# A change to a kernel

A Trainium2 kernel in raw Bass. Each change is traced through the code before it is run; then its result is given, and at the end why.

## The inputs

From the reference program:

~~~python
D_MODEL = 1024
BATCH = 1
SEQ = 512
DEPTH = 1
HEAD_DIM = 128
MIX_WIDTH = D_MODEL
GDN_WIDTH = MIX_WIDTH // 2
RET_WIDTH = MIX_WIDTH - GDN_WIDTH
GDN_HEADS = GDN_WIDTH // HEAD_DIM
RET_HEADS = RET_WIDTH // HEAD_DIM
SHORT_CONV = 4
FFN_CONV = 3
D_FF = ((8 * D_MODEL // 3 + 255) // 256) * 256
CHUNK = 64
RET_ROPE_BASE = 10000.0
EPS = 1e-6
IN_SPLITS = (GDN_WIDTH, GDN_WIDTH, GDN_WIDTH, GDN_WIDTH, GDN_HEADS, GDN_HEADS,
             RET_WIDTH, RET_WIDTH, RET_WIDTH, RET_WIDTH)
IN_COLS = 4 * GDN_WIDTH + 2 * GDN_HEADS + 4 * RET_WIDTH
DEPTH_2 = 2
HEAD_DIM_2 = 64
Q_HEADS = 8
KV_HEADS = 2
GROUP = Q_HEADS // KV_HEADS
ATTN_WIDTH = Q_HEADS * HEAD_DIM_2
KV_WIDTH = KV_HEADS * HEAD_DIM_2
WINDOW = 128
BLOCK = 128
POOL_WIDTH = D_MODEL - ATTN_WIDTH
POOL_WINDOWS = (2, 4, 8, 16)
POOL_GROUPS = len(POOL_WINDOWS)
POOL_GC = POOL_WIDTH // POOL_GROUPS
EVEN_IN = ATTN_WIDTH + 2 * KV_WIDTH + ATTN_WIDTH + POOL_WIDTH + POOL_WIDTH
CONV_WIDTH = D_MODEL
CONV_K = 31
def setup_inputs(seed=0):
    out = dict(first_inputs(seed))
    for name, value in second_inputs(seed + 1).items():
        if name != "x":
            out[name + "_2"] = value
    return out
def setup_inputs(seed=0):
    import zlib
    import numpy as np
    out = dict(_drawn_inputs(seed))
    spreads = {}
    factors = {'gdn_norm_w': 4.504, 'mlp_norm_w': 2.939, 'a_sinks_2': 3.802, 'c_ln_b_2': 4.766}
    for name, (base, spread) in spreads.items():
        noise = np.random.default_rng([zlib.crc32(name.encode()), seed]).standard_normal(out[name].shape)
        drawn = base * np.exp(spread * noise) if base else spread * noise
        out[name] = __import__('jax').numpy.asarray(drawn.astype(out[name].dtype))
    for name, factor in factors.items():
        out[name] = (out[name] * factor).astype(out[name].dtype)
    return out
~~~

## The kernel

This version passes the check below. Parts that the changes do not touch are left out, as marked.

~~~python
import math
from contextlib import ExitStack
import numpy as np
import concourse.bass as bass
from concourse import mybir
P = 128
S = 512
D = 1024
KT = D // P
NB = S // P
H = 4
GW = H * P
IN_COLS = 8 * GW + 2 * H
DFF = 2816
FT = DFF // P
EPS = 1e-6
EXP_SET = 0
LN_EXP_SET = 6
SQRT_SET = 3
SILU_SET = 18
EVEN_IN = 2304
QH = 8
HD2 = 64
CK = 31
NEG = -1e30
SCORE_ORDER = [0, 1, 4, 5, 2, 3, 6, 7]
F32 = mybir.dt.float32
F32R = mybir.dt.float32r
ACT = mybir.ActivationFunctionType
ALU = mybir.AluOpType
AX = mybir.AxisListType
MUL, ADD, SUB = ALU.mult, ALU.add, ALU.subtract
VECS = [("attn_norm_w", 8), ("mlp_norm_w", 8), ("final_norm_w", 8), ("pre0", 8), ("pre1", 8),
        ("post0", 8), ("post1", 8), ("pool_scale", 4), ("dw_b", 8), ("ln_g", 8), ("ln_b", 8),
        ("gdn_norm_w", 1)]
VEC_AT, _n = {}, 0
for _name, _rows in VECS:
    VEC_AT[_name] = _n
    _n += _rows
NVEC = _n
NPAR = 520
U1, U2, U3, U4, U5, U6, U7, U8 = 0, 32, 40, 84, 108, 126, 134, 158
UNITS = 166
M1, M2, M3, M4, M5, M6, M7, M8 = 0, 32, 40, 84, 92, 110, 118, 143
PAIRS = UNITS // 2
FILL = {1: 0, 2: 1, 3: 2, 5: 3, 6: 4, 7: 5, 8: 6}
TAP_PHASES = 4
TAP_STEPS = 8
HEAD = TAP_PHASES * (TAP_STEPS - 1)
GPW = S + HEAD
CONV_AFTER = {2 * k + 4: k for k in range(KT)}
SHIFT_AFTER = 8
SQUARES_AT = {11: (0, 1), 13: (2, 3), 15: (4,), 17: (5,), 19: (6, 7)}
SUMS_AFTER = 20
REST_BANK = [4, 5, 4, 5, 6, 7, 4, 5]
RET_GAP = [21, 22, 23, 24]
ROTATED_AT = {16: (16,), 17: (17,), 18: (18,), 19: (19,), 21: (20,), 22: (21, 22), 23: (23,)}
BK = 8
LEVEL_AT = {21: 2, 22: 3, 23: 4, 24: 5}
FIRST_LEVEL = min(LEVEL_AT.values())
SILU_AT = {3: [0], 4: [1], 5: [2], 6: [3], 7: [4], 8: [5], 9: [6], 10: [7], 11: [8, 9], 12: [10, 11]}
T_AT = min(LEVEL_AT)
QUADS = (U1, U2, U6, U7)
WIDE = (12, U8, U8 + 4)
def unit_half(n):
    for q in QUADS:
        if 0 <= n - 2 * q < 8:
            return q + (n - 2 * q) % 4, (n - 2 * q) // 4
    return n // 2, n % 2
def halves_when_done(u):
    for q in QUADS:
        if 0 <= u - q < 4:
            return 2 * q + 5 + u - q
    for q in WIDE:
        if 0 <= u - q < 4:
            return 2 * q + 8
    return 2 * u + 2
def wide(u):
    return any(0 <= u - q < 4 for q in WIDE)
def split_when_free(p):
    return 4 * p - 2 if 2 * (p - 2) in QUADS else 4 * (p - 1)
def m7(n):
    return M7 + n + (1 if n > SHIFT_AFTER else 0)
def squares_before(st):
    return 8 * (st if st < 3 else st - 1)
def loads_before(p):
    n = 0
    for q in range(p % 2, p + 1, 2):
        n += 0 if q < 2 else 3 if U6 <= 2 * q < U7 else 2
    return n
def build(nc, a, const, out):
    ctx = ExitStack()
    with ctx:
        base = (nc.sbuf_base + 31) // 32 * 32
        def at(name, shape, dt, off):
            return nc.alloc_sbuf_tensor_at(name, shape, dt, offset=base + off)
        def sem(name):
            return ctx.enter_context(nc.semaphore(name))
        RAW = at("raw", [P, 2, KT, 256], F32, 0)
        WH = at("w_hi", [P, 4, 4, P], F32R, 16384)
        WL = at("w_lo", [P, 4, 4, P], F32R, 24576)
        XA = at("x_a", [P, KT, 2, S], F32R, 32768)
        AR = 65536
        G = 204800
        IDENT = at("ident", [P, P], F32, G)
        ONES = at("ones", [P, P], F32, G + 512)
        RSTD = at("rstd", [P, S], F32, G + 1024)
        ACC = at("acc", [P, S], F32, G + 3072)
        PAR = at("params", [P, NPAR], F32, G + 5120)
        VEC = PAR[:, 0:NVEC]
        GCW = PAR[:, 88:136].rearrange("p (i t) -> p i t", i=4)
        MCW = PAR[:, 136:268].rearrange("p (i t) -> p i t", i=3)
        DCW = PAR[:, 272:520].rearrange("p (i t) -> p i t", i=CK)
        RCOL = at("rstd_col", [P, NB], F32, G + 7200)
        CB = at("const_bias", [P, 4], F32, G + 7232)
        KQ = at("kq", [P, H, 2, S], F32, AR)
        V = at("v", [P, H, S], F32, AR + 16384)
        RV = at("ret_v", [P, H, NB, P], F32, AR + 24576)
        XT = at("x_t", [P, KT, S], F32, AR + 16384)
        GT = at("gates", [P, 8, S], F32, AR + 32768)
        M = at("m", [P, NB * H, P], F32, AR + 32768)
        T = at("t", [P, NB * H, P], F32, AR + 40960)
        TT = at("tt", [P, NB * H, P], F32, AR + 49152)
        QKT = at("qkt", [P, NB * H, P], F32, AR + 57344)
        GRAM = at("k_gram", [P, NB * H, P], F32, AR + 57344)
        DIAG = at("k_gram_diagonal", [P, NB * H, P], F32, AR + 65536)
        QSQ = at("q_sq_and_o_sq", [P, H, S], F32, AR + 112640)
        EB = at("eb", [P, NB * H, P], F32, AR + 65536)
        XZ = at("xz", [P, NB, H, P], F32, AR + 73728)
        LB = at("lb", [P, NB * H, P], F32, AR + 73728)
        RR = at("rr", [P, H, S], F32, AR + 73728)
        VB = at("vb", [P, H, P], F32, AR + 81920)
        KD = at("kd", [P, H, P], F32, AR + 86016)
        UU = at("uu", [P, H, P], F32, AR + 90112)
        QD = at("qd", [P, H, P], F32, AR + 92160)
        ST8 = at("state", [P, H, P], F32, AR + 94208)
        CS = at("cos_sin", [P, 2, S], F32, AR + 96256)
        DR = at("ret_decay", [P, H, S], F32, AR + 100352)
        RQ = at("rq", [P, 2, S], F32, AR + 108544)
        RK = at("rk", [P, 2, S], F32, AR + 112640)
        RS = at("ret_s", [P, 2, S], F32, AR + 116736)
        SC = at("scratch", [P, 4, S], F32, AR + 124960)
        MASK = at("masks", [P, 3 * P + 6 * 64], F32, AR + 133152)
        AB = at("ab", [16, S], F32, AR + 136224)
        ABR = at("ab_raw", [P, KT, 8], F32, AR + 138272)
        SM = at("small", [P, 12, 16], F32, G + 7264)
        ABW = at("ab_hi_lo", [P, KT, 16], F32R, AR + 116736)
        ABT = SM[:, 0:2, :].rearrange("p a b -> p (a b)").rearrange("p (c e) -> p c e", e=8)
        UPPER = MASK[:, 0:P]
        LOWER = MASK[:, P:2 * P]
        BLOCK = MASK[:, 2 * P:3 * P]
        EYEB = MASK[:, 3 * P:3 * P + BK]
        BLOCK32 = MASK[:, 3 * P + BK:3 * P + BK + 32]
        DQ = at("blocks_cut", [P, NB * H, 32], F32, AR + 73728)
        DH = at("blocks_half", [P, NB * H, 16], F32, AR + 73728 + 2048)
        DB = at("blocks", [P, NB * H, BK], F32, AR + 73728 + 3072)
        XD = at("blocks_inv", [P, NB * H, BK], F32, AR + 73728 + 4096)
        XS = at("row_spread", [P, NB * H, BK], F32, AR + 73728 + 5120)
        XP = at("row_product", [P, NB * H, BK], F32, AR + 73728 + 6144)
        GG = SM[:, 2, :]
        BETA = SM[:, 3, :]
        RKN = SM[:, 0, :]
        VBETA = SM[:, 1, :]
        KBETA = SM[:, 9, :]
        KSSQ = SM[:, 10, :]
        GC = SM[:, 4, :]
        EGC = SM[:, 5, :]
        BEN = SM[:, 6, :]
        KDC = SM[:, 7, :]
        SPR = SM[:, 8, :]
# ... lines 171 to 231 left out
        raw_in = [sem("raw_in0"), sem("raw_in1")]
        w_hi, w_lo = sem("w_hi_ready"), sem("w_lo_ready")
        half_done = sem("half_done")
# ... lines 235 to 242 left out
        first_in = sem("first_weights_in")
# ... lines 244 to 253 left out
        sp_in, sp_done, gb_ready = sem("softplus_in"), sem("softplus_exp"), sem("g_beta_ready")
        g_copied, kssq_ready, rk_ready = sem("k_gram_copied"), sem("k_ssq_ready"), sem("k_1_over_norm")
        gu_ready, osq_added = sem("gu_ready"), sem("o_and_q_squares_added")
        gc_filled, gc_ready, lb_ready = sem("gc_filled"), sem("gc_ready"), sem("lb_ready")
        gcb_filled, eb_ready, x1_ready = sem("gcb_filled"), sem("eb_ready"), sem("x1_ready")
        dmm_ready, dexp, dt_ready = sem("dmm_ready"), sem("decay_exp"), sem("dt_ready")
        g_filled, m_ready, qk_filled = sem("g_filled"), sem("m_ready"), sem("qk_filled")
        qkt_ready, t2_ready = sem("qkt_ready"), sem("t2_ready")
        blocks_cut = sem("blocks_cut")
        tt_filled, tt_ready = sem("tt_filled"), sem("tt_ready")
        xp_filled, xs_ready = sem("xp_filled"), sem("xs_ready")
        txp_filled, upd_done = sem("txp_filled"), sem("upd_done")
        t_filled, t_taken = sem("t_filled"), sem("t_taken")
        rot_ready = sem("ret_rotated")
        rs_filled, rs_ready = sem("ret_s_filled"), sem("ret_s_ready")
        ro_filled, ro_ready = sem("ret_o_filled"), sem("ret_o_ready")
        rsq_ready, rssq_filled, rr_ready = sem("ret_sq"), sem("ret_ssq_filled"), sem("ret_rstd")
        tok_filled, tokv_ready, tokk_ready = sem("tok_filled"), sem("tok_v_ready"), sem("tok_k_ready")
        ks_filled, vb_corrected = sem("key_state_filled"), sem("values_corrected")
        u_filled, u_ready = sem("u_filled"), sem("u_ready")
        qd_ready = sem("qd_ready")
        so_filled, o_ready, s_ready = sem("so_filled"), sem("gdn_o_ready"), sem("state_ready")
        gate_done, head_gated = sem("gate_silu"), sem("head_gated")
        res_copied = sem("late_residual_copied")
        rv_done = sem("ret_v_block_done")
        ff_conv, ff_silu = sem("ff_conv"), sem("ff_silu")
        sc_filled, sc_ready, p_exp, p_ready = (sem("scores_filled"), sem("scores_max"),
                                               sem("probs_exp"), sem("probs_ready"))
        pt_filled, pt_ready = sem("pt_filled"), sem("pt_ready")
        ov_filled, ov_taken = sem("att_o_filled"), sem("att_o_taken")
        pool_ready, py_filled, py_taken = sem("pooled_ready"), sem("pool_y_filled"), sem("pool_y_taken")
        ff_prod, ff_hi, ff_lo = sem("ff_product"), sem("ff_hi"), sem("ff_lo")
        sig_done = sem("sigmoid_done")
        tap_rounded, tap_parts = sem("tap_hi_ready"), sem("tap_parts_ready")
        tapw_ready, glu_ready = sem("tap_weights_ready"), sem("glu_ready")
        g_hi, g_lo = sem("glu_hi_ready"), sem("glu_lo_ready")
        cv_filled, cv_copied, cv_ready = sem("conv_filled"), sem("conv_phase_copied"), sem("conv_ready")
        shift_sum, shift_filled = sem("shift_sum_ready"), sem("shift_filled")
        var_ready = sem("var_ready")
        mean_squared = sem("ln_mean_squared")
        centered, lsq_ready, lsq_added = sem("ln_centered"), sem("ln_square_ready"), sem("ln_square_added")
        acc5_ready, dsum_ready, lnsum_filled = sem("pre1_squares_added"), sem("ln_dsum_ready"), sem("ln_sums_filled")
        ln_in, ln_done = sem("ln_in"), sem("ln_silu")
        vt_filled, vt_ready = sem("att_v_filled"), sem("att_v_ready")
        wpost_in, y_done, ysq_done = sem("post_w_in"), sem("y_block_done"), sem("y_squared")
        yss_ready, ysd_ready = sem("y_sum_ready"), sem("y_deviation_ready")
        yinv_ready = sem("y_1_over_rms")
        rest_filled, rest_taken, ot_ready = sem("x_t_filled"), sem("x_t_taken"), sem("out_ready")
        block = ctx.enter_context(nc.Block())
        def f32(ap):
            return ap.bitcast(F32)
        def vec(name, k=0):
            c = VEC_AT[name] + k
            return VEC[:, c:c + 1]
        @block.sync
        def _(sp):
            def rows(w, r0, n, c0):
                return w[r0:r0 + n * P, bass.ds(c0, 256)].rearrange("(k p) c -> p k c", p=P)
            def free_slot(p):
                sp.wait_ge(w_lo, split_when_free(p))
            def wide_pair(p, w, r0, c0):
                for k in (0, 2):
                    sp.dma_start(RAW[:, p % 2, 2 * k:2 * k + 4, :].rearrange("p (k t) c -> p k (t c)", t=2),
                                 w[r0 + k * P:r0 + (k + 2) * P, c0:c0 + 512]
                                 .rearrange("(k p) c -> p k c", p=P)).then_inc(raw_in[p % 2], 16)
            def pair(p, slot, w, c0, r0=0, n=8):
                m = n // 2
                for k0, kn in ((0, m), (m, n - m)):
                    sp.dma_start(RAW[:, slot, k0:k0 + kn, :], rows(w, r0 + k0 * P, kn, c0)) \
                        .then_inc(raw_in[slot], 16)
            w_in = a["w_in"][0]
            def first_weights(k):
                sp.dma_start(RAW[:, :, k, :], w_in[k * P:(k + 1) * P, 512:1024]
                             .rearrange("p (s c) -> p s c", s=2)).then_inc(x_in[k] if k else first_in, 16)
            sp.dma_start(PAR[:, 0:88], a["params"][:, 0:88]).then_inc(par_in, 16)
            first_weights(0)
            for k in range(1, KT):
                sp.dma_start(XT[:, k, :], a["x"][:, k, :]).then_inc(x_in[k], 16)
# ... lines 332 to 346 stand in the diff
                         .broadcast_to([P, 4])).then_inc(c2_in, 16)
            sp.dma_start(MASK[:, :], const["masks"]).then_inc(c2_in, 16)
            sp.dma_start(CS[:, :, :], const["cos_sin"]).then_inc(c2_in, 16)
            R = 4 * GW + 8
            starts += [1024, 1280, R + 1024, R + 1280, R, R + 512, R + 256, R + 768,
                      R + 1536, R + 1792, 1536, 1792]
            for p in range(4, 16):
                free_slot(p)
                if wide(2 * p):
                    wide_pair(p, w_in, (p - 6) * 512, starts[6])
                else:
                    pair(p, p % 2, w_in, starts[p])
                if p == 4:
                    sp.dma_start(DR[:, :, :], const["ret_decay"]).then_inc(dr_in, 16)
                if p == 13:
                    sp.wait_ge(ro_ready, 4)
                    sp.dma_start(XT2[:, :, :], a["x"]).then_inc(x2_in, 16)
            w_out = a["w_out"][0]
            for p in range(16, 20):
                free_slot(p)
                c0 = (p - 16) * 256
                for k0, r0 in ((0, GW), (4, 0)):
                    sp.dma_start(RAW[:, p % 2, k0:k0 + 4, :], rows(w_out, r0, 4, c0)) \
                        .then_inc(raw_in[p % 2], 16)
            w_up = a["w_up"][0]
            with sp.Fori(0, 11) as i:
                for s in range(2):
                    sp.wait_ge(w_lo, i * 8 + 4 * (U3 // 2 + s - 1))
                    pair(0, s, w_up, i * 256 + s * DFF)
            w_down = a["w_down"][0]
            with sp.Fori(0, 2) as i:
                for j in range(6):
                    sp.wait_ge(w_lo, i * 24 + 4 * (U4 // 2 + j - 1))
                    g = j % 3
                    pair(0, j % 2, w_down, i * 512 + 256 * (j // 3), r0=g * D, n=8 if g < 2 else 6)
            w5 = a["a_w_in_2"][0]
            for p in range(U5 // 2, U6 // 2):
                free_slot(p)
                j = p - U5 // 2
                if j in (0, 1, 3, 4):
                    c0 = (0 if j < 2 else 768) + 128 * ((j + 1) % 2 if j > 2 else j)
                    for kv in range(2):
                        sp.dma_start(RAW[:, p % 2, :, kv * P:(kv + 1) * P],
                                     w5[:, c0 + kv * 256:c0 + kv * 256 + P]
                                     .rearrange("(k p) c -> p k c", p=P)).then_inc(raw_in[p % 2], 16)
                else:
                    pair(p, p % 2, w5, {2: 512, 5: 1280, 6: 1536, 7: 1792, 8: 2048}[j])
                if j == 1:
                    sp.wait_ge(half_done, 2 * U5)
                    sp.dma_start(ALI[:, :, :], const["alibi"]).then_inc(ali_in, 16)
                    sp.dma_start(PW[:, :, :], a["b_pool_w_2"][0].rearrange("g c d -> c g d")) \
                        .then_inc(ali_in, 16)
                    sp.dma_start(ITAB[:, :, :], const["inv_cnt"]).then_inc(ali_in, 16)
                    sp.dma_start(SINK[:, :], a["a_sinks_2"][0].rearrange("(a n) -> a n", a=1)
                                 .broadcast_to([P, QH])).then_inc(ali_in, 16)
            w6 = a["ab_w_out_2"][0]
            for p in range(U6 // 2, U7 // 2):
                free_slot(p)
                c0 = (p - U6 // 2) * 256
                for kv in range(2):
                    sp.dma_start(RAW[kv * 64:(kv + 1) * 64, p % 2, 0:4, :],
                                 w6[kv * 256:(kv + 1) * 256, c0:c0 + 256]
                                 .rearrange("(t d) c -> d t c", d=HD2)).then_inc(raw_in[p % 2], 16)
                sp.dma_start(RAW[:, p % 2, 4:8, :], rows(w6, 512, 4, c0)).then_inc(raw_in[p % 2], 16)
            w7 = a["c_w_in_2"][0]
            for p in range(U7 // 2, U7 // 2 + 8):
                free_slot(p)
                j = p - U7 // 2
                for ab in range(2):
                    sp.dma_start(RAW[:, p % 2, :, ab * P:(ab + 1) * P],
                                 w7[:, ab * D + j * P:ab * D + (j + 1) * P]
                                 .rearrange("(k p) c -> p k c", p=P)).then_inc(raw_in[p % 2], 16)
                if j == 2:
                    sp.wait_ge(op_src, 32)
                    sp.dma_start(WPOST[:, :], a["post_norm_2"][1:2, :].broadcast_to([P, D])) \
                        .then_inc(wpost_in, 16)
            for p in range(U7 // 2 + 8, U8 // 2):
                free_slot(p)
                pair(p, p % 2, w7, 2 * D + (p - U7 // 2 - 8) * 256)
# ... lines 426 to 430 left out
            for b in range(NB):
                for g in (1, 0):
                    if b == NB - 1 and g == 0:
                        continue
                    sp.wait_ge(ot_ready, 2 * b + 2 - g)
                    sp.dma_start(out[0, b * P:(b + 1) * P, g * 512:(g + 1) * 512],
                                 YTOK[:, b, g * 512:(g + 1) * 512]).then_inc(out_done, 16)
            sp.wait_ge(out_done, 32 * NB)
# ... lines 439 to 444 left out
        def raw_half(n):
            kn = half_k(n)
            u, hf = unit_half(n)
            if wide(u):
                return RAW[:, (u // 2) % 2, 2 * (n % 4):2 * (n % 4) + 2, :].rearrange("p k (t c) -> p (k t) c", t=2)
            r = RAW[:, (u // 2) % 2, kn * hf:kn * hf + kn, :]
            t = u % 2
            if by_heads(n):
                return r.rearrange("p k (v t d) -> p k v t d", v=2, t=2)[:, :, :, t, :]
            return r[:, :, t * P:(t + 1) * P]
        def ring_half(w, n):
            w = w[:, n % 4, 0:half_k(n), :]
            return w.rearrange("p k (v d) -> p k v d", v=2) if by_heads(n) else w
        def first_raw(k):
            return RAW[:, :, k, :].rearrange("p s (t c) -> p s t c", t=2)
# ... lines 460 to 462 left out
        def _(gp):
            def split_lo(n, later=0):
                gp.wait_ge(w_hi, later + n + 1)
                nc.gpsimd.tensor_tensor(ring_half(WL, n), raw_half(n), f32(ring_half(WH, n)), SUB) \
                    .then_inc(w_lo, 1)
# ... lines 468 to 474 left out
            for k in range(KT):
                if k < KT - 1:
                    gp.wait_ge(first_hi, k + 1)
                else:
                    gp.wait_ge(w_hi, 8)
                ins = nc.gpsimd.tensor_tensor(first_ring(WL, k), first_raw(k), f32(first_ring(WH, k)), SUB)
                if k < KT - 1:
                    ins.then_inc(first_lo, 1)
                else:
                    ins.then_inc(w_lo, 8)
# ... lines 485 to 515 left out
            def tap_weights(k, parts=(0, 1)):
                if k == 1:
                    gp.wait_ge(half_done, 2 * U7)
# ... lines 519 to 535 left out
                    .then_inc(acc5_ready, 1)
            squares_added_at = {U7 + 1: (1, 2, 3), U7 + 3: (4, 5)}
            tap_weights_at = {U7 + 5: 1, U7 + 6: 2, U7 + 7: 3, U7 + 8: 4, U7 + 9: 5, U7 + 11: 6, U7 + 13: 7}
            for u in range(U4, UNITS):
                split_lo(2 * u)
                split_lo(2 * u + 1)
                if u == U6 + 3:
                    tap_parts_made()
                if u in (U6 + 4, U6 + 5):
                    tap_weights(0, parts=(u - U6 - 4,))
                for i in squares_added_at.get(u, ()):
                    add_square(i)
                if u in tap_weights_at:
                    tap_weights(tap_weights_at[u])
        @block.scalar
        def _(act):
            steps = [0]
            def table(n):
                nc.scalar.add_instruction(mybir.InstLoadActFuncSet(
                    name=nc.get_next_instruction_name(), act_func_set_id=n,
                    engine=mybir.EngineType.Activation, ins=[], outs=[]))
            def step(ins):
                steps[0] += 1
                ins.then_inc(achain, 1)
                act.wait_ge(achain, steps[0])
            def split_hi(n, i=None):
                p = unit_half(n)[0] // 2
                if n >= UNITS * 2:
                    return
                if i is None:
                    act.wait_ge(raw_in[p % 2], 16 * loads_before(p))
                    act.wait_ge(half_done, n - 3)
                else:
                    act.wait_ge(raw_in[p % 2], i * 32 + 16 * loads_before(p))
                    act.wait_ge(half_done, i * 8 + n - 3)
                nc.scalar.activation(ring_half(WH, n), raw_half(n), ACT.Copy).then_inc(w_hi, 1)
            def splits(u):
                split_first(u)
                split_second(u)
            def split_first(u):
                if u not in QUADS and u - 1 not in QUADS and u not in (U1 + 2, U1 + 3, U2 + 2):
                    split_hi(2 * u + 3)
            def split_second(u):
                if u not in QUADS and u + 1 not in QUADS and u not in (U1 + 1, U1 + 2, U2 + 1):
                    split_hi(2 * u + 4)
            def operand_hi(src, dst, scale):
                nc.scalar.activation(dst, src, ACT.Copy, scale=scale).then_inc(op_hi, 1)
            def square(st, k, src, dst, buffers=2):
                if k >= buffers:
                    act.wait_ge(acc_done, squares_before(st) + k - buffers + 1)
                nc.scalar.activation(dst, src, ACT.Square).then_inc(sq_ready, 1)
            def stat(st):
                table(LN_EXP_SET)
                rstd(st)
            def rstd(st, out=RSTD[:, :], summed=PS[:, 7, :]):
                act.wait_ge(stat_filled, st + 1)
                step(nc.scalar.activation(RSTD[:, :], summed, ACT.Ln, bias=CB[:, 0:1], scale=1.0 / D))
                nc.scalar.activation(out, RSTD[:, :], ACT.Exp, scale=-0.5).then_inc(rstd_ready, 1)
            nc.scalar.dma_start(XT[:, 0, :], a["x"][:, 0, :]).then_inc(x_in[0], 16)
            table(EXP_SET)
            act.wait_ge(par_in, 16)
            act.wait_ge(ones_ready, 4)
            def first_tile(k):
                act.wait_ge(x_in[k], 32 if k else 16)
                operand_hi(XT[:, k, :], XA[:, k, 0, :], vec("attn_norm_w", k))
                if k == 0:
                    act.wait_ge(first_in, 16)
                if k >= 4:
                    act.wait_ge(first_done if k < 7 else half_done, k - 3)
                ins = nc.scalar.activation(first_ring(WH, k), first_raw(k), ACT.Copy)
                if k < KT - 1:
                    ins.then_inc(first_hi, 1)
                else:
                    ins.then_inc(w_hi, 8)
            def x_square(k):
                square(0, k, XT[:, k, :], PS[:, 4 + k % 3, :], buffers=3)
            first_tile(0)
            for k in range(1, KT):
# ... lines 614 to 621 stand in the diff
                act.wait_ge(conv_ready, u + 1)
                d = KQ[:, u % 4, u // 4, :] if u < 8 else V[:, u - 8, :]
                nc.scalar.activation(d, d, ACT.Silu).then_inc(silu_done, 1)
            def values(c):
                act.wait_ge(tok_filled, 2 * c + 2)
                for h in range(H):
                    nc.scalar.activation(VB[:, h, :], PS[:, 5, h * P:(h + 1) * P], ACT.Copy,
                                         scale=VBETA[:, 4 * c + h:4 * c + h + 1]).then_inc(tokv_ready, 1)
            def new_values(c):
                act.wait_ge(u_filled, c + 1)
                nc.scalar.activation(UU[:, :, :], PS[:, 7, :].rearrange("p (h v) -> p h v", h=H), ACT.Copy) \
                    .then_inc(u_ready, 1)
            def outputs(c):
                act.wait_ge(so_filled, 2 * c + 1)
                nc.scalar.activation(KQ[:, :, 1, c * P:(c + 1) * P],
                                     PS[:, 6, :].rearrange("p (h i) -> p h i", h=H), ACT.Copy) \
                    .then_inc(o_ready, 1)
            def inverse_columns(l):
                s = 1 << l
                for c in range(NB):
                    act.wait_ge(t_filled, 4 * (l - FIRST_LEVEL - 1) + c + 1)
                    t_, ps = (x.rearrange("p h (b two s) -> p h b two s", two=2, s=s)[:, :, :, 0, :]
                              for x in (T[:, 4 * c:4 * c + 4, :],
                                        PS[:, 4 + c, :].rearrange("p (h i) -> p h i", h=H)))
                    nc.scalar.activation(t_, ps, ACT.Copy).then_inc(t_taken, 1)
            def output_squares(c, n):
                act.wait_ge(op_src, 4)
                act.wait_ge(o_ready, c + n)
                nc.scalar.activation(RR[:, :, c * P:(c + n) * P], KQ[:, :, 1, c * P:(c + n) * P], ACT.Square) \
                    .then_inc(rsq_ready, 1)
            def ret_out(h):
                act.wait_ge(ro_filled, h + 1)
                nc.scalar.activation(RV[:, h, :, :].rearrange("p b i -> p (b i)"), PS[:, 6, :], ACT.Copy) \
                    .then_inc(ro_ready, 1)
            def ret_values():
                act.wait_ge(rcol_ready, 1)
                act.wait_ge(bank_free, 12)
                for b in range(NB):
                    if b < NB - 1:
                        act.wait_ge(rv_done, b + 1)
                    else:
                        act.wait_ge(half_done, halves_when_done(15))
                    nc.scalar.activation(RV[:, :, b, :], PS[:, b, :].rearrange("p (h d) -> p h d", h=H),
                                         ACT.Copy, scale=RCOL[:, b:b + 1]).then_inc(bank_free, 1)
            def copy_blocks():
                act.wait_ge(c2_in, 64)
                act.wait_ge(m_ready, 1)
                for r in range(0, P, 32):
                    nc.scalar.activation(DQ[r:r + 32, :, :], M[r:r + 32, :, r:r + 32], ACT.Copy) \
                        .then_inc(blocks_cut, 1)
                nc.scalar.activation(XD[:, :, :], EYEB.unsqueeze(1).broadcast_to([P, 16, BK]), ACT.Copy) \
                    .then_inc(blocks_cut, 1)
            def ret_norm(r):
                table(LN_EXP_SET)
                act.wait_ge(rssq_filled, r + 1)
                rr = RR[:, 2 * r:2 * r + 2, :]
                step(nc.scalar.activation(rr, MX[:, 0:2, :], ACT.Ln, bias=CB[:, 0:1], scale=1.0 / P))
                nc.scalar.activation(rr, rr, ACT.Exp, scale=-0.5).then_inc(rr_ready, 1)
            def ret_operand(h):
                act.wait_ge(op_src, h + 1)
                operand_hi(RV[:, h, :, :].rearrange("p b i -> p (b i)"), XA[:, h, 0, :], 1.0)
            for u in range(U1, U2):
                if u != 14:
                    if u == 15:
                        ret_values()
                    else:
                        split_first(u)
                    if u == 16:
                        copy_blocks()
                    if u == 26:
                        new_values(0)
                    split_second(u)
                for i in SILU_AT.get(u, ()):
                    tile_silu(i)
                if u == 12:
                    act.wait_ge(silu_done, 8)
                    table(LN_EXP_SET)
# ... lines 699 to 704 left out
                    nc.scalar.activation(GRAM[:, :, :].rearrange("p a i -> p (a i)"),
                                         MX.rearrange("p b s -> p (b s)"), ACT.Copy).then_inc(g_copied, 1)
                if u == 13:
# ... lines 708 to 715 left out
                    split_hi(31)
                    split_hi(32)
                    split_hi(33)
# ... lines 719 to 726 left out
                if u == T_AT - 1:
                    act.wait_ge(tt_filled, 1)
                    nc.scalar.activation(TT[:, :, :].rearrange("p a i -> p (a i)"),
                                         MX.rearrange("p b s -> p (b s)"), ACT.Copy).then_inc(tt_ready, 1)
# ... lines 731 to 757 left out
                if u == 31:
                    output_squares(0, 3)
                    act.wait_ge(half_done, 2 * U2 - 1)
# ... lines 761 to 770 left out
            split_hi(2 * U2 + 2)
            split_hi(2 * U2 + 3)
# ... lines 773 to 781 left out
            split_hi(2 * U2 + 4)
            head_operand(0)
            split_hi(2 * U2 + 5)
# ... lines 785 to 787 left out
            split_hi(2 * U2 + 6)
            head_operand(2)
            split_hi(2 * U2 + 7)
# ... lines 791 to 801 left out
            split_hi(2 * U3 + 3)
            stat(1)
            table(SILU_SET)
            def gate_and_product(j, n):
# ... lines 806 to 808 left out
                else:
                    act.wait_ge(ff_prod, n + (j - 1))
                    nc.scalar.activation(ACTS[:, bass.ds(n + (j - 2), 1), 0, :]
                                         .rearrange("p a s -> p (a s)"), PRODF[:, j - 2, :], ACT.Copy) \
                        .then_inc(ff_hi, 1)
            for j in range(4):
                if j > 0:
                    split_hi(2 * (U3 + j) + 3)
                    gate_and_product(j - 1, 0)
                split_hi(2 * (U3 + j) + 4)
            with act.Fori(0, 10) as i:
                for j in range(4):
                    split_hi(2 * (U3 + 4 + j) + 3, i)
# ... lines 822 to 825 left out
                    split_hi(2 * (U3 + 4 + j) + 4, i)
# ... lines 827 to 843 left out
            split_hi(2 * U5 + 1)
            from_down(KT - 2)
            split_hi(2 * U5 + 2)
# ... lines 847 to 864 left out
            for u in range(U5, U6):
# ... lines 866 to 874 left out
                if j == 0:
                    act.wait_ge(vt_filled, 1)
                    nc.scalar.activation(VS[:, :, :], PS[:, 7, :].rearrange("p (b d) -> p b d", b=NB),
                                         ACT.Copy).then_inc(vt_ready, 1)
                if 2 <= j <= 9:
                    act.wait_ge(pt_filled, j - 1)
                    lo = 1 if j - 2 < 2 else 0
                    nc.scalar.activation(PTS[:, :, lo:2, :],
                                         PS[:, 6:8, :].rearrange("p b (t w i) -> p (b t) w i", t=2, w=2)
                                         [:, :, lo:2, :], ACT.Copy).then_inc(pt_ready, 1)
                if 1 <= j <= 8:
                    probs(j - 1)
                if 2 <= j <= 9:
                    b, tp = (j - 2) // 2, (j - 2) % 2
                    act.wait_ge(ov_filled, j - 1)
                    nc.scalar.activation(MIXF[:, 2 * tp:2 * tp + 2, b * P:(b + 1) * P],
                                         PS[:, 6, 0:256].rearrange("p (t i) -> p t i", t=2),
                                         ACT.Copy).then_inc(ov_taken, 1)
                if j >= 0:
                    split_second(u)
                if j == 9:
# ... lines 896 to 898 left out
                    for g in range(4):
                        nc.scalar.activation(PL[:, g, :], MX[:, g, :], ACT.Copy,
# ... lines 901 to 909 left out
            split_hi(2 * U6 + 2)
            split_hi(2 * U6 + 3)
# ... lines 912 to 916 left out
            split_hi(2 * U6 + 4)
            split_hi(2 * U6 + 5)
            for u in range(U6, U7):
                splits(u)
                k = u - U6
                if k == 1:
                    nc.scalar.activation(DCWH[:, 1:32, :], DCW[:, :, :], ACT.Copy).then_inc(tap_rounded, 1)
# ... lines 924 to 927 left out
            act.wait_ge(half_done, 2 * U7)
            square(4, KT - 1, PS[:, (M6 + KT - 1) % 4, :], SQ3[:, 1, :])
            split_hi(2 * U7 + 2)
            rstd(4, out=RPOST)
            split_hi(2 * U7 + 3)
# ... lines 933 to 945 left out
            split_hi(2 * U7 + 4)
            split_hi(2 * U7 + 5)
            pre1_operand(5)
            split_hi(2 * U7 + 6)
            split_hi(2 * U7 + 7)
# ... lines 951 to 956 left out
            for k in range(IN_PSUM, KT):
                nc.scalar.activation(RES[:, k, :], YT[k], ACT.Copy).then_inc(res_copied, 1)
            split_hi(2 * U7 + 8)
            split_hi(2 * U7 + 9)
            rstd(5, summed=PRE1_STAT)
            def gated(k):
# ... lines 963 to 969 left out
                nc.scalar.activation(GH[:, k % 2, HEAD:], GLU[:, k % 2, :], ACT.Copy).then_inc(g_hi, 1)
# ... lines 971 to 973 left out
            def last_phase(k):
                act.wait_ge(cv_filled, k + 1)
                for r in range(4):
                    nc.scalar.activation(CV[32 * r:32 * r + 32, k, :], PS[96:128, 4 + r, :], ACT.Copy) \
# ... lines 978 to 990 left out
            for n in range(24):
                u = U7 + n
                if n >= 4:
                    split_hi(2 * u + 3)
# ... lines 995 to 1009 left out
                if n >= 3:
                    split_hi(2 * u + 4)
# ... lines 1012 to 1025 left out
            split_hi(2 * U8 + 3)
            def x_by_token(k):
                act.wait_ge(rest_filled, k + 1)
                nc.scalar.activation(REST[:, :, k * P:(k + 1) * P],
                                     PS[:, REST_BANK[k], :].rearrange("p (b f) -> p b f", b=NB),
                                     ACT.Copy).then_inc(rest_taken, 1)
            for k in range(3, KT + 1):
# ... lines 1033 to 1038 left out
                split_hi(2 * U8 + k + 1)
                if k in (4, 5):
                    x_by_token(k - 4)
            def square_by_token(g, b):
                if b < NB - 1:
                    act.wait_ge(y_done, 3 * g + b + 1)
                else:
                    act.wait_ge(half_done, 2 * U8 + 8 * (g + 1))
# ... lines 1047 to 1056 left out
            split_hi(2 * U8 + 10)
# ... lines 1058 to 1060 left out
            split_hi(2 * U8 + 11)
            square_by_token(0, NB - 1)
            for k in range(4):
                split_hi(2 * U8 + 12 + k)
# ... lines 1065 to 1072 left out
        def _(dve):
# ... lines 1074 to 1080 left out
            def tile_done(u):
                dve.wait_ge(half_done, halves_when_done(u))
# ... lines 1083 to 1371 left out
            dve.wait_ge(half_done, 2 * U3)
# ... lines 1373 to 1375 left out
            with dve.Fori(0, 11) as i:
                late[0] = i * PER
                for j in range(4):
                    dve.wait_ge(half_done, i * 8 + 2 * (U3 + j + 1))
# ... lines 1380 to 1459 left out
            for u in range(U5, U6):
# ... lines 1461 to 1497 left out
            def post(st, name, f, yt):
                dve.wait_ge(rstd_ready, st + 1)
                made = {}
                def scaled_tile(k):
                    if k >= 2:
                        dve.wait_ge(op_src, 24 + k - 1)
                    if k == KT - 1:
                        dve.wait_ge(half_done, 2 * U7 + 1)
# ... lines 1506 to 1518 left out
            for k in range(KT):
                if k == KT - 1:
                    accumulate(4, k - 1, SQ3[:, (k - 1) % 2, :])
                tile_done(U6 + k)
# ... lines 1523 to 1530 left out
            def evict(n):
                tile_done(U7 + n)
# ... lines 1533 to 1680 left out
        def _(pe):
# ... lines 1682 to 1689 left out
            def half_unit(n, out, X, k0, kn, first, last, fill=None, later=None, midst=None):
                for s_ in (w_hi, w_lo):
                    pe.wait_ge(s_, n + 1 if later is None else later + (n + 1))
                for k in range(kn):
                    if k == 2 and midst is not None:
                        midst()
                    if fill is not None:
                        operand(8 * fill + k0 + k)
                    ins = three(out, WH[:, n % 4, k, :], WL[:, n % 4, k, :],
                                X[:, k0 + k, 0, :], X[:, k0 + k, 1, :],
                                first and k == 0, last and k == kn - 1)
                ins.then_inc(half_done, 1)
# ... lines 1702 to 1708 left out
            def four_first_halves(m, X, fill):
                for k in range(2):
                    pe.wait_ge(op_hi, 8 * fill + k + 1)
                    for j in range(4):
                        if k == 0:
                            pe.wait_ge(bank_free, m + j - 3)
                            pe.wait_ge(w_hi, 2 * U7 + j + 1)
                            pe.wait_ge(w_lo, 2 * U7 + j + 1)
                        out = PS[:, (m + j) % 4, :]
                        mm(out, WH[:, j, k, :], X[:, k, 0, :], start=k == 0, stop=False)
                        mm(out, WL[:, j, k, :], X[:, k, 0, :], start=False, stop=False)
                    pe.wait_ge(op_lo, 8 * fill + k + 1)
                    for j in range(4):
                        mm(PS[:, (m + j) % 4, :], WH[:, j, k, :], X[:, k, 1, :], start=False, stop=False)
                for k, j in ((2, 0), (2, 1), (2, 2), (3, 0), (3, 1), (2, 3), (3, 2), (3, 3)):
                    if j == 0:
                        operand(8 * fill + k)
                    ins = three(PS[:, (m + j) % 4, :], WH[:, j, k, :], WL[:, j, k, :],
                                X[:, k, 0, :], X[:, k, 1, :], False, False)
                    if k == 3:
                        ins.then_inc(half_done, 1)
            def four_second_halves(m, X, fill):
                for k0 in (0, 2):
                    for j in range(4):
                        if k0 == 0:
                            pe.wait_ge(w_hi, 2 * U7 + 4 + j + 1)
                            pe.wait_ge(w_lo, 2 * U7 + 4 + j + 1)
                        elif j == 2:
                            pre1_stat()
                        for k in (k0, k0 + 1):
                            if j == 0:
                                operand(8 * fill + 4 + k)
                            ins = three(PS[:, (m + j) % 4, :], WH[:, j, k, :], WL[:, j, k, :],
                                        X[:, 4 + k, 0, :], X[:, 4 + k, 1, :], False, k == 3)
                        if k0 == 2:
                            ins.then_inc(half_done, 1)
            def first_units():
                for k in range(6):
# ... lines 1747 to 1749 left out
                    for j in range(4):
                        mm(PS[:, j, :], WH[:, j, kk, :], XA[:, k, 0, :], start=k == 0, stop=False)
                    pe.wait_ge(op_lo, k + 1)
                    for j in range(4):
                        mm(PS[:, j, :], WH[:, j, kk, :], XA[:, k, 1, :], start=False, stop=False)
                    pe.wait_ge(first_lo, k + 1)
                    for j in range(4):
                        ins = mm(PS[:, j, :], WL[:, j, kk, :], XA[:, k, 0, :], start=False, stop=False)
                        if k == 3:
                            ins.then_inc(half_done, 1)
                        elif k < 3 and j == 3:
                            ins.then_inc(first_done, 1)
                for j in range(4):
                    if j == 1:
                        stat(0)
                    for k in (6, 7):
                        if j == 0:
                            pe.wait_ge(first_hi if k == 6 else w_hi, 7 if k == 6 else 8)
                            pe.wait_ge(first_lo if k == 6 else w_lo, 7 if k == 6 else 8)
                            operand(k)
                        ins = three(PS[:, j, :], WH[:, j, k % 4, :], WL[:, j, k % 4, :],
                                    XA[:, k, 0, :], XA[:, k, 1, :], False, k == KT - 1)
                    ins.then_inc(half_done, 1)
            def two_units(q, m, X, k0, j0, fill=None):
                for k in range(4):
                    if fill is not None:
                        operand(8 * fill + k0 + k)
                    for j in (j0, j0 + 1):
                        n = 2 * q + k0 + j
                        if k == 0:
                            if k0 == 0 and m >= 4:
                                pe.wait_ge(bank_free, m + j - 3)
                            pe.wait_ge(w_hi, n + 1)
                            pe.wait_ge(w_lo, n + 1)
                        ins = three(PS[:, (m + j) % 4, :], WH[:, n % 4, k, :], WL[:, n % 4, k, :],
                                    X[:, k0 + k, 0, :], X[:, k0 + k, 1, :], k0 + k == 0, k0 + k == KT - 1)
                        if k == 3:
                            ins.then_inc(half_done, 1)
            def unit(u, m, X, fill=None, later=None, mlater=None, between=None, third=None, second=None):
                for q in QUADS:
                    if 0 <= u - q < 4:
# ... lines 1791 to 1794 left out
                        if u == U7:
                            four_first_halves(m, X, fill)
                            four_second_halves(m, X, fill)
                        if q == U7:
# ... lines 1799 to 1822 left out
            def wide_half(n, X, fill=None, last_of=None):
# ... lines 1824 to 1826 left out
                for s_ in (w_hi, w_lo):
# ... lines 1828 to 1830 left out
                w, wl = (r[:, n % 4, :, :].rearrange("p t c -> p (t c)") for r in (WH, WL))
# ... lines 1832 to 1838 left out
                ins.then_inc(half_done, 1)
            def ret_value_blocks():
                for b in range(NB):
                    for k in (6, 7):
                        n = 24 + k
                        if b == 0:
                            pe.wait_ge(w_hi, n + 1)
                            pe.wait_ge(w_lo, n + 1)
                        w, wl = (r[:, n % 4, :, :].rearrange("p t c -> p (t c)") for r in (WH, WL))
                        xh, xl = (XA[:, k, q, b * P:(b + 1) * P] for q in range(2))
                        ins = three(PS[:, b, :], xh, xl, w, wl, False, k == KT - 1)
                        if b == NB - 1:
                            ins.then_inc(half_done, 1)
                        elif k == KT - 1:
                            ins.then_inc(rv_done, 1)
            def last_blocks(n0):
                first_two = [(0, 4), (0, 5), (0, 6), (1, 4), (0, 7), (1, 5), (1, 6), (1, 7)]
                for b, k in first_two + [(b, k) for b in (2, 3) for k in range(4, KT)]:
                    n = n0 + k
                    if b == 0:
                        pe.wait_ge(w_hi, n + 1)
                        pe.wait_ge(w_lo, n + 1)
                    w, wl = (r[:, n % 4, :, :].rearrange("p t c -> p (t c)") for r in (WH, WL))
                    xh, xl = (XB[:, k, q, b * P:(b + 1) * P] for q in range(2))
                    ins = three(PS[:, (M8 + 4 + b) % 4, :], xh, xl, w, wl, False, k == KT - 1)
                    if b == NB - 1:
                        ins.then_inc(half_done, 1)
# ... lines 1866 to 2181 left out
            for u in range(U5, U6):
# ... lines 2183 to 2196 left out
            for k in range(KT):
                unit(U6 + k, M6 + k, XB, fill=4 if k == 0 else None)
# ... lines 2199 to 2231 left out
            for n in range(24):
                unit(U7 + n, m7(n), XA, fill=5 if n == 0 else None, second=ln_sums if n == SUMS_AFTER + 1 else None)
# ... lines 2234 to 2289 left out
_AS_GIVEN = ["w_in", "gdn_a_log", "gdn_dt_bias", "w_out", "w_up", "w_down", "post_norm_2", "a_w_in_2", "a_sinks_2",
# ... lines 2291 to 2325 left out
~~~

## The check

Each version is built for the chip and then run in the instruction-level simulator with its race detector on. The run must end, and the outputs must be finite and agree with the reference within bounds. A version can fail by a data race, a semaphore race, a deadlock, NaN or inf, wrong values, a read of memory that it has not written, or a refusal by the build. The simulator fills memory that was never written with NaN and refuses most reads of bytes that still belong to an earlier tile.

## Change 1, to the kernel above

~~~diff
--- before.py
+++ after.py
@@ -332,15 +332,17 @@
                 first_weights(k)
             sp.dma_start(PAR[:, 88:NPAR], a["params"][:, 88:NPAR]).then_inc(taps_in, 16)
             starts = [512, 768, 0, 256]
+            def half_pair(p, k0):
+                sp.dma_start(RAW[:, p % 2, k0:k0 + 4, :], rows(w_in, k0 * P, 4, starts[p])).then_inc(raw_in[p % 2], 16)
             sp.wait_ge(first_lo, 4)
-            for p in (2, 3):
-                sp.dma_start(RAW[:, p % 2, 0:4, :], rows(w_in, 0, 4, starts[p])).then_inc(raw_in[p % 2], 16)
+            half_pair(2, 0)
             sp.dma_start(IDENT[:, :], const["ident"]).then_inc(ident_in, 16)
+            sp.wait_ge(w_lo, 8)
+            half_pair(2, 4)
+            half_pair(3, 0)
+            half_pair(3, 4)
             sp.dma_start(ABR[:, :, :], w_in[:, 4 * GW:4 * GW + 8].rearrange("(k p) c -> p k c", p=P)) \
                 .then_inc(ab_in, 16)
-            sp.wait_ge(w_lo, 8)
-            for p in (2, 3):
-                sp.dma_start(RAW[:, p % 2, 4:8, :], rows(w_in, 512, 4, starts[p])).then_inc(raw_in[p % 2], 16)
             sp.dma_start(ALD[:, 0:4], a["gdn_a_log"][0].rearrange("(a n) -> a n", a=1)
                          .broadcast_to([P, 4])).then_inc(c2_in, 16)
             sp.dma_start(ALD[:, 4:8], a["gdn_dt_bias"][0].rearrange("(a n) -> a n", a=1)
@@ -614,8 +616,10 @@
                 first_tile(k)
                 x_square(k - 1)
             x_square(KT - 1)
-            split_hi(8)
             table(LN_EXP_SET)
+            act.wait_ge(raw_in[0], 16)
+            act.wait_ge(half_done, 5)
+            nc.scalar.activation(ring_half(WH, 8), raw_half(8), ACT.Copy).then_inc(w_hi, 1)
             rstd(0)
             split_hi(9)
             def tile_silu(u):
~~~

### Trace

1. Hunks.
 - SP hunk: adds `half_pair(p, k0)`, which loads four k-tiles of `w_in` into `RAW[:, p % 2, k0:k0+4, :]` and increments `raw_in[p % 2]` by 16. The order was (2,0), (3,0), ident, ABR, wait `w_lo` 8, (2,4), (3,4). It becomes (2,0), ident, wait `w_lo` 8, (2,4), (3,0), (3,4), ABR.
 - Scalar hunk: `split_hi(8)` becomes an open-coded copy placed after `table(LN_EXP_SET)`, waiting `raw_in[0]` 16 and `half_done` 5. It touches WH slot 0, RAW slot 0 and `w_hi`.

2. Shapes and addresses of the loads. `half_pair(2, 0)` writes `RAW[:, 0, 0:4, :]` from `rows(w_in, 0, 4, 512)`. `half_pair(2, 4)` writes `RAW[:, 0, 4:8, :]` from row 512. `half_pair(3, 0)` and `(3, 4)` do the same in slot 1 with column `starts[3]` = 256, and `starts[2]` = 0 for p = 2. Correcting the column just given for `half_pair(2, 0)`: it is `starts[2]` = 0, not 512. These are the same sources and destinations as before. `starts` is defined before its first use.

3. Are the first weights still being read when they are overwritten? `first_weights(k)` fills `RAW[:, :, k, :]`. `half_pair(2, 0)` follows `sp.wait_ge(first_lo, 4)`: GpSimd has finished k = 0..3, each after `gp.wait_ge(first_hi, k + 1)`, so Scalar's reads are over too. The other three loads follow `w_lo` 8, which GpSimd raises after k = 7, itself behind `w_hi` 8. Loading (3,0) later only strengthens this. Both readers are closed by those two waits.

4. Is anything starved by the later (3,0) or ABR? `w_lo` 8 needs `w_hi` 8, raised by `first_tile(7)`. Its needs are `x_in[7]` at 32 and `half_done` 4 (k - 3 = 4). PE raises four `half_done` at k = 3, from first tiles only. None of that needs `raw_in[1]` or `ab_in`, so SP passes. Readers of ABR wait on `ab_in` in lines left out; the count of 16 is unchanged, and whether a wait there could sit before `w_lo` 8 in GpSimd's or PE's order is not printed. ABR was formerly issued before SP's `w_lo` wait, so this question stays unproved, though PE's `first_units` shows no such need in its printed part.

5. The new `half_done` wait. `split_hi(8)` waited n - 3 = 5; the new line waits 5. PE's count is 4 after k = 3 and 5 after j = 0 of the last loop, which finishes half 4 in ring slot 0. `ring_half(WH, 8)` is slot 8 % 4 = 0. GpSimd's WL slot 0 is rewritten only behind `w_hi` 9. The ring reuse is therefore ordered. Half 5 needs only `w_hi` and `w_lo` 8, so no cycle arises here.

6. The table load moved ahead of the copy. The copy uses `ACT.Copy`; the Trainium skill's page on ScalarE activation LUTs says copy appears in every set as filler. `rstd(0)` still follows the table. The `Square` calls precede it. Values are unaffected.

7. The new data wait. `unit_half(8)`: for q = 0, 8 - 0 is not below 8; for the other quads the difference is negative; so unit 4, half 0. p = 2. `loads_before(2)` runs q = 0, 2 and adds 0 + 2 = 2, so the old wait was `raw_in[0]` 32: both loads complete. The new wait is 16. `raw_half(8)` reads `RAW[:, 0, 0:4, 0:128]`, written, of these two loads, only by `half_pair(2, 0)`. Does 16 imply that this load has landed?

8. Increments on `raw_in[0]` from zero: `half_pair(2, 0)` gives 16 and `half_pair(2, 4)` gives 16. The first weights use `first_in` and `x_in`, so nothing else comes before. Between the two issues SP runs only the ident DMA and `sp.wait_ge(w_lo, 8)`. Does `w_lo` 8 depend on the first load's completion? Its chain is `w_hi` 8, `first_hi`, `x_in[k]`, `first_in`, `half_done` and `first_done`; `raw_in[0]` is not in it. Scalar's first `raw_in[0]` wait is the new one, after `first_tile(7)`. So both loads may be in flight together.

9. Could the `half_done` 5 wait repair this? It needs `w_hi` and `w_lo` at 8 and operand tiles of XA, again without `raw_in[0]`. It even tends to place Scalar's read after SP may have issued (2,4). Could being on one SP queue repair it? The Trainium skill's DMA page says completion is not FIFO per issuing engine, and that two DMAs in flight on one semaphore can fill a count before the earlier has fully landed. For example, twelve engine completions of (2,0) plus four of (2,4) make 16 while part of k-tiles 0..3 is missing. The wait of 16 can thus be met by different increments. On that interleaving the copy into WH and the later GpSimd subtraction could read old first-weight bytes.

10. Compare the other waits on this semaphore. `split_hi(9)` is again unit 4, p = 2, and waits 32, both loads. For p = 3, `loads_before(3)` = 2, so `raw_in[1]` 32 covers both. For p = 4, `free_slot(4)` waits `w_lo` 12, which follows `w_hi` past 9 and so the 32 wait; increments there are ordered. Every other printed `raw_in` wait is a full total of what may be in flight. The partial 16 is the sole exception.

11. Remaining count: `w_hi` is raised once for half 8, so GpSimd's `split_lo(8)` at `w_hi` 9 and PE's wait at 9 keep their values. Scalar's `achain` is untouched, since the copy is not a `step`.

12. Weighing. Ring reuse, overwriting, tables and counts hold. The fault is `act.wait_ge(raw_in[0], 16)` with two unordered loads of 16 each on that semaphore. The ambiguity exists in the order graph on every schedule, while wrong bytes need an unlucky completion order. With a detector on, the semaphore race should be reported first; the associated data race on RAW ranks second. The main doubt is whether the detector treats same-queue DMA increments as ordered, which the skill does not support. Forecast: a semaphore race at the new wait.

Verdict before the run: it fails with a semaphore race (chance of passing: 12 in 100).

### Result

The version failed with a semaphore race.

~~~text
SemaphoreRace: SP (I-167) increments semaphore 100:raw_in0 from 16 to 32 and is not ordered after Activation (I-1101)'s wait for it >= 16, which can be met by SP (I-164) (incremented it to 16) and also by this update: on hardware the wait may pass after either.
~~~

## Trying a fix

Steps 7 to 9 found it: I-1101 is the new `act.wait_ge(raw_in[0], 16)`, I-164 `half_pair(2, 0)` and I-167 `half_pair(2, 4)`. The first load needs its own count; `first_in` supplies it, keeping the early copy, while `raw_in[0]` must still total 32.

~~~diff
--- before.py
+++ after.py
@@ -333,13 +333,14 @@
             sp.dma_start(PAR[:, 88:NPAR], a["params"][:, 88:NPAR]).then_inc(taps_in, 16)
             starts = [512, 768, 0, 256]
-            def half_pair(p, k0):
-                sp.dma_start(RAW[:, p % 2, k0:k0 + 4, :], rows(w_in, k0 * P, 4, starts[p])).then_inc(raw_in[p % 2], 16)
+            def half_pair(p, k0, done, n=4):
+                sp.dma_start(RAW[:, p % 2, k0:k0 + n, :], rows(w_in, k0 * P, n, starts[p])).then_inc(done, 16)
             sp.wait_ge(first_lo, 4)
-            half_pair(2, 0)
+            half_pair(2, 0, first_in)
             sp.dma_start(IDENT[:, :], const["ident"]).then_inc(ident_in, 16)
             sp.wait_ge(w_lo, 8)
-            half_pair(2, 4)
-            half_pair(3, 0)
-            half_pair(3, 4)
+            half_pair(2, 4, raw_in[0], n=2)
+            half_pair(2, 6, raw_in[0], n=2)
+            half_pair(3, 0, raw_in[1])
+            half_pair(3, 4, raw_in[1])
             sp.dma_start(ABR[:, :, :], w_in[:, 4 * GW:4 * GW + 8].rearrange("(k p) c -> p k c", p=P)) \
                 .then_inc(ab_in, 16)
@@ -618,5 +619,5 @@
             x_square(KT - 1)
             table(LN_EXP_SET)
-            act.wait_ge(raw_in[0], 16)
+            act.wait_ge(first_in, 32)
             act.wait_ge(half_done, 5)
             nc.scalar.activation(ring_half(WH, 8), raw_half(8), ACT.Copy).then_inc(w_hi, 1)
~~~

`first_in` reaches 32 only through `half_pair(2, 0)`, issued after `first_lo` 4 and so after Scalar's `first_in` 16 wait. `raw_in[0]` still totals 32 for half 9, from two loads of two k-tiles; half 10 reads k-tiles 0 to 3 after the same engine's `first_in` 32 wait. Pair 4 follows `w_lo` 12. The remaining risk is an unprinted user of `first_in`, or an `ab_in` wait that the later ABR load starves. Chance of passing: 88 in 100.

The patched version passed the check.

The pass confirms that the first load's own count on `first_in` closes the race, and that moving ABR later starves nothing in this run; the patched version was not run on a chip. It cures the fault without added order and keeps the early copy and the new load order. It gives up one DMA for k-tiles 4 to 7, now split in two. That no left-out line is upset by `first_in` at 32 rests on this run.

## Why change 1 failed

An increment that a wait did not count is safe when it is ordered after the wait, or after the increments that the wait counted; here the second load's increment is ordered after neither. Before the change, `split_hi(8)` waited for the full total of both loads.

A chip could give wrong values: the Trainium skill's DMA page says two DMAs in flight on one semaphore can fill a count before the earlier has landed, so the copy could read stale RAW bytes. This was not run on a chip.

The trace in hindsight. The trace's forecast was right, and steps 7 to 9 decided it. The result settles the doubt in step 12 about whether the detector orders same-queue DMA increments: it did not here. Step 4's doubt about ABR rested on left-out lines; the patched version keeps that order of issue and passed, so it did not hang. The data race ranked second was not reported; in the patched version the `first_in` wait of 32 covers that load. Step 2 first gave column 512 for `half_pair(2, 0)` and corrected it to 0 in the same step. Steps 5 and 8 list too few waits: before the fifth `half_done` PE also calls `operand(k)` for k = 6 and 7, and the chain to `w_lo` 8 also passes `op_lo` and `first_lo` in `first_units` and `acc_done` in `x_square`. None of these is printed as needing `raw_in[0]`, so the forecast does not turn on the omission.

To carry over. When a change waits for only part of the increments that a semaphore gets, check that each increment the wait does not count is ordered after that wait or after the increments that it counts; otherwise wait for the full total, or give the awaited load a separate count.
